# A change to a kernel

A Trainium2 kernel in raw Bass for eight cores. Each change is traced through the code before it is run; then its result is given, and at the end why.

## The inputs

From the reference program:

~~~python
D_MODEL = 1024
BATCH = 1
SEQ = 1024
DEPTH = 1
D_MIX = D_MODEL
D_ATTN = D_MIX // 2
D_CONV = D_MIX - D_ATTN
HEAD_DIM = 64
N_HEADS = D_ATTN // HEAD_DIM
CONV_GROUP = 64
N_CONV_GROUPS = D_CONV // CONV_GROUP
DILATED_CONFIGS = ((128, 1), (512, 4), (2048, 16))
BAND_BLOCK = 128
CONV_WIDTH = 3
FFN_CONV_WIDTH = 3
D_FF = 2816
EPS = 1e-6
kernel_name = "hybrid_dilated_attn_shortconv_convffn"
_drawn_inputs = setup_inputs
def setup_inputs(seed: int = 0) -> dict:
    key = jax.random.key(seed)
    ks = jax.random.split(key, 12)
    f32 = jnp.float32
    n = jax.random.normal
    d_in = 3 * D_ATTN + 3 * D_CONV
    return {
        "x": n(ks[0], (BATCH, SEQ, D_MODEL), f32),
        "norm1_g": 1.0 + 0.02 * n(ks[1], (DEPTH, D_MODEL), f32),
        "w_in": n(ks[2], (DEPTH, D_MODEL, d_in), f32) * D_MODEL ** -0.5,
        "mix_conv_w": n(ks[3], (DEPTH, CONV_WIDTH, D_CONV), f32) * CONV_WIDTH ** -0.5,
        "attn_out_g": 1.0 + 0.02 * n(ks[4], (DEPTH, D_ATTN), f32),
        "conv_out_g": 1.0 + 0.02 * n(ks[5], (DEPTH, D_CONV), f32),
        "w_out": n(ks[6], (DEPTH, D_MIX, D_MODEL), f32) * D_MIX ** -0.5,
        "norm2_g": 1.0 + 0.02 * n(ks[7], (DEPTH, D_MODEL), f32),
        "ffn_up": n(ks[8], (DEPTH, D_MODEL, 2 * D_FF), f32) * D_MODEL ** -0.5,
        "ffn_conv_w": n(ks[9], (DEPTH, FFN_CONV_WIDTH, 2 * D_FF), f32) * FFN_CONV_WIDTH ** -0.5,
        "ffn_down": n(ks[10], (DEPTH, D_FF, D_MODEL), f32) * D_FF ** -0.5,
        "final_norm_g": 1.0 + 0.02 * n(ks[11], (D_MODEL,), f32),
    }
def setup_inputs(seed=0):
    import zlib
    import numpy as np
    out = dict(_drawn_inputs(seed))
    spreads = {}
    factors = {'attn_out_g': 5.34, 'conv_out_g': 5.09, 'norm2_g': 5.042, 'final_norm_g': 2.83}
    for name, (base, spread) in spreads.items():
        noise = np.random.default_rng([zlib.crc32(name.encode()), seed]).standard_normal(out[name].shape)
        drawn = base * np.exp(spread * noise) if base else spread * noise
        out[name] = __import__('jax').numpy.asarray(drawn.astype(out[name].dtype))
    for name, factor in factors.items():
        out[name] = (out[name] * factor).astype(out[name].dtype)
    return out
~~~

## The kernel

This version passes the check below. Parts that the changes do not touch are left out, as marked.

~~~python
from contextlib import ExitStack
import concourse.bass as bass
from concourse import mybir
F32 = mybir.dt.float32
F32R = mybir.dt.float32r
ALU = mybir.AluOpType
ACT = mybir.ActivationFunctionType
P = 128
CORES = 8
EPS = 1e-6
MASKED = -1e30
HALO = 2
OWN = P + HALO
# ... lines 14 to 20 stand in the diff
GROUPS = 4
NEAR = 2 * P
LOT = P // GROUPS
SPAN = LOT + HALO
SPREAD = GROUPS * SPAN
T_HEAD = 2 * GROUPS * SPAN + 2 * SPREAD
OUT_EARLY = 6
# ... lines 28 to 33 left out
WARM_UP = 12
def key_order(S):
    far = S - NEAR
    return [GROUPS * m + g for g in range(GROUPS) for m in reversed(range(far // GROUPS))] + list(range(far, S))
def mixer_steps(NJ):
    steps = [("ss",), ("K", 0, 0), ("pick",), ("K", 0, 1), ("p", "q", 0), ("vs", 0)]
    for j in range(1, NJ):
# ... lines 41 to 47 stand in the diff
            steps.append(("vs", j))
        steps.append(("tp", b))
    steps.pop()
# ... lines 51 to 78 stand in the diff
def mlp_steps(NI):
    steps = []
    for i in range(1, NI):
        steps += [("up", i, "g"), ("up", i, "v")]
        if i >= DOWN_LAG:
            steps.append(("down", i - DOWN_LAG))
        if i == DOWN_LAG:
            steps.append(("residual",))
    steps += [("down", i) for i in range(NI - DOWN_LAG, NI - SIDED)]
    return steps + [("side", i, hf) for hf in range(2) for i in range(NI - SIDED, NI)]
# ... lines 89 to 92 left out
def ring_banks(uses):
    last = {}
    plan = {}
    for n, use in enumerate(uses):
        banks = (2, 3, 4, 5) if use[0] in ("K", "p", "cst") else range(6)
# ... lines 98 to 104 left out
def build_program(nc, head_d, xt, xo, wv, wk, wa, wb, wd, params_d, gf, bias_d, halo_bias_d, out):
    KT, _, S = xt.shape
    D = KT * P
    NT = S // P
    HALF = S // 2
    DA = wv.shape[2]
    NJ = DA // P
# ... lines 112 to 115 left out
    steps = mix_steps + proj_steps + ffn_steps
    uses = [use for use in map(ring_use, steps) if use]
    number = {use: n for n, use in enumerate(uses)}
    banks_of = ring_banks(uses)
    q_tiles = [use for use in uses if use[:2] == ("p", "q")]
    conv_tiles = [use for use in uses if use[0] == "p" and use not in q_tiles]
    a_tiles = q_tiles + conv_tiles[B_FREE:B_FREE + A_RING]
    b_tiles = conv_tiles[:B_FREE] + conv_tiles[B_FREE + A_RING:] + [use for use in uses if use[0] in ("out", "up")]
    a_order = {(what, j): n for n, (what, j) in enumerate((w, j) for w in "qcub" for j in range(NJ))}
    tps = [s for s in mix_steps if s[0] in ("tp", "tph")]
    tp_number = {s: n for n, s in enumerate(tps)}
# ... lines 127 to 133 stand in the diff
            return scope.enter_context(nc.sbuf_tensor(name, shape, dt))
        def sem(name):
            return ctx.enter_context(nc.semaphore(name))
        ident = sb("ident", [P, P])
        mean_all = sb("mean_all", [P, P])
        mean_group = sb("mean_group", [P, P])
        NPAR = KT + 5 * NJ + 3 * 2 * NI
        params = sb("params", [P, NPAR])
        g2 = params[:, 0:KT]
        attn_g = params[:, KT:KT + NJ]
# ... lines 144 to 149 left out
        eps = sb("eps", [P, 1])
# ... lines 151 to 155 left out
        mix = sb("mix", [P, KT, OWN])
        final_ss = sb("final_ss", [P, 4])
        V = sb("V", [P, NT, DA])
        with ExitStack() as mixer:
            with ExitStack() as values:
                with ExitStack() as rows:
                    x_raw = sb("x_raw", [P, X_RING, S], F32, rows)
                sum_parts = sb("sum_parts", [P, X_RING, S], F32R, values)
                x_sq = sb("x_sq", [P, 3, S], F32, values)
                wv_raw = sb("wv_raw", [P, WV_RING, DA], F32, values)
                wv_hi = sb("wv_hi", [P, WV_RING, DA], F32R, values)
# ... lines 167 to 176 stand in the diff
            p_sum = sb("p_sum", [P, HEADS + 1], F32, mixer)
            p_inv = sb("p_inv", [P, HEADS + 1], F32, mixer)
            marker = sb("marker", [P, 1], F32, mixer)
            a_ring = sb("a_ring", [P, A_RING, KT, P], F32, mixer)
            with ExitStack() as split:
                h_hi = sb("h_hi", [P, KT, S], F32R, split)
                h_lo = sb("h_lo", [P, KT, S], F32R, split)
# ... lines 184 to 191 stand in the diff
            y_sq = sb("y_sq", [P, 2, OWN], F32, mixer)
            y_r = sb("y_r", [P, OWN], F32, mixer)
            sb("wd_room", [P, WD_ROOM], F32, mixer)
            b_early = sb("b_early", [P, B_EARLY, KT, P], F32, mixer)
        b_late = sb("b_late", [P, B_LATE, KT, P])
        xm = sb("xm", [P, KT, OWN])
        h2 = sb("h2", [P, KT, OWN])
        with ExitStack() as sums:
            xm_sq = sb("xm_sq", [P, KT, OWN], F32, sums)
        h2_norm = sb("h2_norm", [P, KT, OWN])
# ... lines 202 to 215 left out
        scores = [ctx.enter_context(nc.psum_tensor(f"score{n}", [P, S], F32)) for n in range(2)]
        rest = [ctx.enter_context(nc.psum_tensor(f"bank{n}", [P, 512], F32)) for n in range(4, 8)]
        banks = [t[:, n * HALF:(n + 1) * HALF] for t in scores for n in range(2)] + [t[:, :] for t in rest]
        score = scores[0]
        turn = banks[6]
        pv_bank = banks[7]
# ... lines 222 to 236 left out
        v_by_act, v_by_dve, v_scaled = sem("v_by_act"), sem("v_by_dve"), sem("v_scaled")
# ... lines 238 to 240 left out
        ring_full, ring_drained = sem("ring_full"), sem("ring_drained")
        pads_cleared = sem("pads_cleared")
        score_full, logits_ready = sem("score_full"), sem("logits_ready")
        exps_ready, probs_ready = sem("exps_ready"), sem("probs_ready")
        halo_full, halo_logits, halo_exps, halo_probs = (sem(n) for n in ("halo_full", "halo_logits", "halo_exps", "halo_probs"))
        probT_zeroed = sem("probT_zeroed")
        turn_full, turn_drained = sem("turn_full"), sem("turn_drained")
        pv_full, o_squared, o_stat, o_r_ready, pv_drained = (
            sem(n) for n in ("pv_full", "o_squared", "o_stat", "o_r_ready", "pv_drained"))
# ... lines 250 to 261 left out
        def own(h):
            return slice(HD, P) if h % 2 else slice(0, HD)
        def group_rows(g):
            return slice(g * P // GROUPS, (g + 1) * P // GROUPS)
        def group_keys(g):
            return slice(g * FAR, (g + 1) * FAR)
        def far_place(g, start):
            start += g % 2 * (2 * P - FAR)
            return slice(start, start + FAR)
        def by_group(t):
            return t.rearrange("p (i g) -> p g i", g=GROUPS)
        def spread(t):
            return t.rearrange("p (g r) -> p g r", r=SPAN)[:, :, 0:LOT]
        HALO_COL = (GROUPS - 1) * SPAN - HALO
        T_NEAR = 2 * GROUPS * SPAN
        def turned(t):
            if t >= 2 * (GROUPS - 1):
                at = T_NEAR + (t - 2 * (GROUPS - 1)) * SPREAD
                return slice(at, at + SPREAD - HALO), slice(0, SPREAD - HALO)
            seen = {0: (0, LOT), 1: (0, SPAN + LOT), 2: (SPAN, SPAN + LOT), 3: (2 * SPAN, 3 * SPAN), 4: (2 * SPAN, 4 * SPAN - HALO),
# ... lines 282 to 287 stand in the diff
        def pieces(k):
            return k + 2
        sum_hi, sum_lo = (sum_parts[:, k % X_RING, :] for k in (KT - 3, KT - 2))
        def x_load(k, part):
            if k == 0:
                return (head_in, x_rest_in)[first_row.index(part)], 16
# ... lines 294 to 298 left out
        def _(sp):
# ... lines 300 to 313 left out
            def load_a(n):
                _, what, j = a_tiles[n]
                if n >= A_RING:
                    sp.wait_ge(ring_full, number[a_tiles[n - A_RING]] + 1)
                sp.dma_start(a_ring[:, n % A_RING], wa[a_order[what, j]]).then_inc(a_in[n % A_RING], 16)
            def load_b(n):
                if n >= B_RING:
                    sp.wait_ge(ring_full, number[b_tiles[n - B_RING]] + 1)
# ... lines 322 to 341 left out
            sp.wait_ge(v_full, NT)
            sp.wait_ge(ss_split, 1)
            sp.dma_start(bias[:], bias_d).then_inc(bias_in, 16)
            sp.dma_start(halo_prob[:], halo_bias_d).then_inc(halo_in, 16)
# ... lines 346 to 349 left out
            sp.wait_ge(ring_full, number["K", NJ - 1, 1] + 1)
# ... lines 351 to 353 left out
            sp.wait_ge(logits_ready, HEADS)
            for n in range(B_EARLY, B_RING + B_FREE):
                load_b(n)
            sp.wait_ge(ring_full, number[conv_tiles[-1]] + 1)
            sp.wait_ge(pv_full, NJ)
# ... lines 359 to 371 left out
        def _(pool):
            made = 0
            def const(ins):
                nonlocal made
                made += 1
                ins.then_inc(consts, 1)
# ... lines 378 to 388 left out
            pool.wait_ge(ring_full, number["K", 0, 0] + 1)
            for h in range(HEADS):
                pool.memset(probT[:, h, :], 0.0).then_inc(probT_zeroed, 1)
        @block.scalar
        def _(act):
            chain = 0
            def rsqrt(dst, src, done, bias):
                nonlocal chain
                chain += 1
                act.activation(dst, src, ACT.Ln, bias=bias).then_inc(act_chain, 1)
                act.wait_ge(act_chain, chain)
                act.activation(dst, dst, ACT.Exp, scale=-0.5).then_inc(done, 1)
            def split_wk(j):
                act.wait_ge(wk_in, 16 * (j + 1))
                if j >= WK_RING:
                    act.wait_ge(ring_full, number["K", j - WK_RING, 1] + 1)
                act.activation(wk_hi[:, j % WK_RING], wk_raw[:], ACT.Copy).then_inc(wk_hi_made, 1)
            def split_wd(i):
# ... lines 407 to 409 left out
                act.activation(wd_hi[:, i % WD_RING], wd_raw[:, i % WD_RING], ACT.Copy).then_inc(wd_hi_made, 1)
            act.dma_start(wv_raw[:, 0, :], wv[0]).then_inc(wv_in[0], 16)
            act.preload_act_table_set("natural_log_exp_and_others")
            for k in range(KT):
                n = k % WV_RING
                if k >= 1:
# ... lines 416 to 418 left out
                    act.activation(wv_hi[:, n, :], wv_raw[:, n, :], ACT.Copy).then_inc(wv_hi_made, 1)
                for part in (first_row if k == 0 else whole):
                    act.wait_ge(*x_load(k, part))
                    act.activation(h_hi[:, k, part], x_piece(k, part), ACT.Copy, scale=g1[:, k:k + 1]).then_inc(h_hi_made, 1)
                if k >= 3:
                    act.wait_ge(ss_summed, k - 2)
                for part in (first_row if k == 0 else whole):
                    act.activation(x_sq[:, 0 if k == 0 else 1 + k % 2, part], x_piece(k, part), ACT.Square).then_inc(x_squared, 1)
# ... lines 427 to 430 left out
            act.activation(sum_hi, x_sq[:, 0, :], ACT.Copy).then_inc(ss_hi_made, 1)
            for s in range(0, NT, 2):
                act.wait_ge(v_full, s + 1)
                act.activation(V[:, s, :], banks[s], ACT.Copy).then_inc(v_by_act, 1)
            def mlp_tile(s):
# ... lines 436 to 441 left out
                else:
                    act.wait_ge(a_made, i + 1)
                    act.activation(a_hi[:, i, :], a_full[:, i % 2, :], ACT.Copy).then_inc(a_hi_made, 1)
            for s in steps:
# ... lines 446 to 450 left out
                elif s[0] == "K":
                    _, j, hf = s
                    if hf == 0 and j < NJ - 1:
                        split_wk(j + 1)
                elif s[0] == "exp":
                    h = s[1]
                    act.wait_ge(logits_ready, h + 1)
                    rows = prob[:, h % PROB_RING, :]
                    act.activation(rows, rows, ACT.Exp, bias=m_neg[:, h:h + 1],
# ... lines 460 to 476 stand in the diff
                    act.wait_ge(probT_zeroed, h + 1)
                    act.activation(probT[:, h, T_NEAR:T_HEAD].rearrange("p (t g r) -> p t g r", t=2, r=SPAN)[:, :, :, 0:LOT],
                                   turn[:, 0:NEAR].rearrange("p (t g i) -> p t g i", t=2, g=GROUPS), ACT.Copy)
                    act.activation(probT[:, h, 0:T_NEAR].rearrange("p (g c r) -> p c g r", c=2, r=SPAN)[:, :, :, 0:LOT],
                                   turn[:, NEAR:WIDTH].rearrange("p (c g i) -> p c g i", c=2, g=GROUPS),
                                   ACT.Copy).then_inc(turn_drained, 1)
# ... lines 483 to 495 stand in the diff
                    act.activation(y[:, j % 2, :], cu[:, 2:WIDE], ACT.Copy, scale=mix_w[:, 2, j:j + 1]).then_inc(y_started, 1)
                elif s[0] == "p" and s[1] == "b":
                    j = s[2]
                    act.wait_ge(ring_drained, number[s] + 1)
                    act.activation(y_sq[:, j % 2, :], y[:, j % 2, :], ACT.Square).then_inc(y_squared, 1)
                elif s[0] == "cst":
                    j = s[1]
                    act.wait_ge(ring_full, number[s] + 1)
                    if j >= 1:
                        act.wait_ge(ring_drained, number["cst", j - 1] + 1)
                    rsqrt(y_r[:, :], banks[banks_of[s][0]][:, 0:OWN], y_r_ready, eps[:, 0:1])
                elif use and use[0] == "out":
                    d = s[1]
                    act.wait_ge(ring_drained, number[use] + 1)
                    act.activation(h2[:, d, :], xm[:, d, :], ACT.Copy, scale=g2[:, d:d + 1]).then_inc(h2_ready, 1)
                    act.activation(xm_sq[:, d, :], xm[:, d, :], ACT.Square).then_inc(xm_squared, 1)
# ... lines 512 to 521 left out
            for hf in range(2):
                act.wait_ge(down_full, hf + 1)
                squares = (h2, h2_norm)[hf].rearrange("p k t -> p (k t)")[:, 0:HALF]
                act.activation(squares, down_banks[hf], ACT.Square, scale=float(D) ** -0.5,
                               accum_out=final_ss[:, hf:hf + 1]).then_inc(final_squared, 1)
# ... lines 527 to 531 left out
            act.activation(result[:, DVE_OUT:D], result[:, DVE_OUT:D], ACT.Copy, scale=final_ss[:, 3:4]).then_inc(second_ready, 1)
# ... lines 533 to 535 left out
        def _(dve):
            chain = 0
            def link(ins):
                nonlocal chain
                chain += 1
                ins.then_inc(dve_chain, 1)
                return chain
# ... lines 543 to 551 left out
            for k in range(KT):
# ... lines 553 to 561 left out
                for m, part in enumerate(first_row if k == 0 else whole):
                    dve.wait_ge(h_hi_made, m + 1 if k == 0 else pieces(k))
                    dve.scalar_tensor_tensor(out=h_lo[:, k, part], in0=x_piece(k, part), scalar=g1[:, k:k + 1],
                                             in1=h_hi[:, k, part].bitcast(F32), op0=ALU.mult, op1=ALU.subtract).then_inc(h_made, 1)
                if k >= 1:
# ... lines 567 to 569 left out
                    dve.tensor_tensor(x_sq[:, 0, :], x_sq[:, 0, :], x_sq[:, 1 + k % 2, :], ALU.add).then_inc(ss_summed, 1)
# ... lines 571 to 573 left out
            for s in range(1, NT, 2):
                dve.wait_ge(v_full, s + 1)
                dve.tensor_copy(V[:, s, :], banks[s]).then_inc(v_by_dve, 1)
            def mlp_tile(s):
# ... lines 578 to 580 left out
                dve.wait_ge(ring_full, number[use] + 1)
# ... lines 582 to 591 left out
                for tap in (1, 0):
                    dve.wait_ge(dve_chain, made)
                    ins = dve.scalar_tensor_tensor(out=zw, in0=p[:, tap:tap + P], scalar=ffn_w[:, tap, tile:tile + 1],
# ... lines 595 to 597 left out
                ins.then_inc(ring_drained, 1)
# ... lines 599 to 601 left out
                else:
                    dve.wait_ge(silu_done, i + 1)
                    dve.wait_ge(ring_drained, number[use] + 1)
                    dve.tensor_tensor(a_full[:, n, :], act_z[:, n, :], zw, ALU.mult).then_inc(a_made, 1)
                    if i >= SPLIT_LAG:
                        split_wd(i - SPLIT_LAG)
            def add_squares(d):
# ... lines 609 to 611 left out
                dve.tensor_tensor(xm_sq[:, 0, :], xm_sq[:, 0, :], xm_sq[:, d, :], ALU.add).then_inc(squares_summed, 1)
            def low_part(i):
                dve.wait_ge(a_hi_made, i + 1)
                dve.tensor_tensor(a_lo[:, i, :], a_full[:, i % 2, :], a_hi[:, i, :].bitcast(F32),
                                  ALU.subtract).then_inc(a_lo_made, 1)
            for s in steps:
                use = ring_use(s)
                p = banks[banks_of[use][0]] if use else None
                if use and use[0] != "up":
# ... lines 621 to 628 stand in the diff
                    for k in range(KT):
                        ins = dve.scalar_tensor_tensor(out=h_own[:, k, :], in0=x_own[:, k, :], scalar=g1[:, k:k + 1],
                                                       in1=rstd[:, WIDE0:S], op0=ALU.mult, op1=ALU.mult)
                    ins.then_inc(h_own_ready, 1)
                elif s[0] == "pick":
                    diagonal = mix.rearrange("p k t -> p (k t)")[:, 0:S].rearrange("p (t q) -> p t q", q=P)
                    picked = link(dve.tensor_tensor(diagonal, rstd[:, :].rearrange("p (t q) -> p t q", q=P),
                                                    ident[:, :].unsqueeze(1).broadcast_to([P, NT, P]), ALU.mult))
                    dve.wait_ge(dve_chain, picked)
                    read_off = link(dve.tensor_reduce(rstd_col[:, :], diagonal, mybir.AxisListType.X, ALU.add))
                elif s[0] == "vs":
                    if s[1] == 0:
                        dve.wait_ge(dve_chain, read_off)
                        dve.wait_ge(v_by_act, NT // 2)
                        dve.wait_ge(v_by_dve, NT // 2)
                    for t in range(s[1] * NT // (NJ - 1), (s[1] + 1) * NT // (NJ - 1)):
                        ins = dve.tensor_scalar(V[:, t, :], V[:, t, :], rstd_col[:, t:t + 1], None, ALU.mult)
                    ins.then_inc(v_scaled, 1)
                elif s[0] == "K":
                    _, j, hf = s
                    dve.tensor_tensor(half(keys[:, j, :], hf), p, half(rstd, hf), ALU.mult).then_inc(ring_drained, 1)
                    if hf == 0 and j < NJ - 1:
                        split_wk(j + 1)
                elif s[0] == "p":
                    _, what, j = s
                    if what == "q":
                        if j == 0:
                            dve.wait_ge(dve_chain, zeroed)
# ... lines 657 to 663 stand in the diff
                    elif what == "u":
                        dve.wait_ge(ring_drained, number["p", "c", j] + 1)
                        dve.tensor_tensor(cu[:, :], p[:, 0:WIDE], c_sb[:, :], ALU.mult).then_inc(ring_drained, 1)
                    else:
                        yj = y[:, j % 2, :]
                        dve.wait_ge(y_started, j + 1)
                        for tap in (1, 0):
                            n = link(dve.scalar_tensor_tensor(out=yj, in0=cu[:, tap:tap + OWN], scalar=mix_w[:, tap, j:j + 1],
                                                              in1=yj, op0=ALU.mult, op1=ALU.add))
                            dve.wait_ge(dve_chain, n)
                        dve.tensor_tensor(yj, p[:, 0:OWN], yj, ALU.mult).then_inc(ring_drained, 1)
                elif s[0] == "cst":
                    j = s[1]
                    dve.wait_ge(y_r_ready, j + 1)
                    dve.scalar_tensor_tensor(out=mix[:, NJ + j, :], in0=y[:, j % 2, :], scalar=conv_g[:, j:j + 1],
                                             in1=y_r[:, :], op0=ALU.mult, op1=ALU.mult).then_inc(ring_drained, 1)
                elif s[0] == "qk":
                    j = s[1]
                    if j == 0:
                        dve.wait_ge(bias_in, 16)
                    dve.wait_ge(score_full, j + 1)
                    for h in (2 * j, 2 * j + 1):
                        if h >= PROB_RING:
                            dve.wait_ge(turn_full, tp_number["tp", h - PROB_RING] + 1)
                        dve.memset(marker[:, 0:1], 0.0)
                        done = link(dve.tensor_tensor_reduce(prob[:, h % PROB_RING, :], banks[h % 2], bias[:, h, :],
# ... lines 690 to 703 stand in the diff
                    dve.wait_ge(exps_ready, h + 1)
                    inverse = link(dve.reciprocal(p_inv[:, h:h + 1], p_sum[:, h:h + 1]))
                    dve.wait_ge(dve_chain, inverse)
                    rows = prob[:, h % PROB_RING, :]
# ... lines 708 to 725 stand in the diff
                    if d >= 2:
                        add_squares(d - 1)
                    if d == KT - 1:
                        add_squares(d)
                elif s[0] == "up" and s != ("up", 0, "g"):
                    if s == ("up", 0, "v"):
                        mlp_tile(("up", 0, "g"))
                    mlp_tile(s)
                    if s == ("up", 0, "v"):
                        for d in range(KT):
                            dve.tensor_tensor(h2_norm[:, d, :], h2[:, d, :], rstd2[:, :], ALU.mult).then_inc(h2_scaled, 1)
# ... lines 737 to 745 left out
            for hf in range(2):
                dve.wait_ge(final_squared, hf + 1)
                dve.tensor_tensor(half(result, hf), down_banks[hf], half(gf_row, hf), ALU.mult).then_inc(final_scaled, 1)
                if hf == 0:
                    dve.tensor_tensor(final_ss[:, 2:3], final_ss[:, 0:1], eps[:, 0:1], ALU.add).then_inc(final_first, 1)
            dve.wait_ge(final_scaled, 2)
            dve.wait_ge(final_rstd, 1)
            dve.tensor_scalar(result[:, 0:DVE_OUT], result[:, 0:DVE_OUT], final_ss[:, 3:4], None, ALU.mult).then_inc(result_ready, 1)
        @block.tensor
        def _(pe):
# ... lines 756 to 771 left out
            for k in range(KT - 1):
# ... lines 773 to 780 left out
                for t in tokens:
                    ins = pe.matmul(banks[t], h_lo[:, k, t * P:(t + 1) * P], wv_hi[:, n, :], start=False, stop=False)
                ins.then_inc(v_step, 1)
# ... lines 784 to 791 left out
            def free_ring(use):
                bank, before = banks_of[use]
                if before == "scores":
                    pe.wait_ge(logits_ready, HEADS)
# ... lines 796 to 800 left out
            def ring_tile(use, tile, rhs, ks, p, first, last):
                for k in ks:
                    if use[0] == "out" and k not in mixed:
                        if k >= NJ:
                            pe.wait_ge(ring_drained, number["cst", k - NJ] + 1)
                        else:
                            pe.wait_ge(pv_drained, k + 1)
# ... lines 808 to 812 left out
                    ins = pe.matmul(p, tile[:, k, :], rhs(k), start=first and k == ks[0], stop=last and k == ks[-1])
# ... lines 814 to 822 left out
            def out_tile(d, ks, first, last):
                use = ("out", d)
                p = free_ring(use) if first else banks[banks_of[use][0]]
                return ring_tile(use, weights(use), lambda k: mix[:, k, :], ks, p[:, 0:OWN], first, last)
            mixed = set()
            for s in steps:
                if s[0] == "ss":
# ... lines 830 to 832 left out
                    for hf in range(2):
                        pe.matmul(half(score, hf), mean_parts[:, :], half(sum_hi, hf), start=True, stop=False)
                        ins = pe.matmul(half(score, hf), mean_parts[:, :], half(sum_lo, hf), start=False, stop=True)
                    ins.then_inc(ss_full, 1)
                elif s[0] == "K":
# ... lines 838 to 841 left out
                    for k in range(KT):
                        ins = product(p, (wk_hi[:, n, k, :], wk_lo[:, n, k, :]),
                                      (half(h_hi[:, k, :], hf), half(h_lo[:, k, :], hf)), k == 0, k == KT - 1)
                    ins.then_inc(ring_full, 1)
                elif s[0] == "p":
                    p = free_ring(s)
                    pe.wait_ge(h_own_ready, 1)
                    tokens = slice(0 if s[1] in "cu" else HALO, WIDE)
                    ring_tile(s, weights(s), lambda k: h_own[:, k, tokens], range(KT), p[:, 0:WIDE - tokens.start],
                              True, True).then_inc(ring_full, 1)
                elif s[0] == "cst":
                    j = s[1]
                    p = free_ring(s)
                    pe.wait_ge(y_squared, j + 1)
                    pe.matmul(p[:, 0:OWN], mean_group[:, :], y_sq[:, j % 2, :], start=True, stop=True).then_inc(ring_full, 1)
# ... lines 857 to 888 stand in the diff
                    else:
# ... lines 890 to 901 stand in the diff
                    pe.wait_ge(turn_drained, max(tp_number[t] for t in (("tph",), ("tp", 2 * j), ("tp", 2 * j + 1))) + 1)
# ... lines 903 to 928 stand in the diff
                elif s[0] == "up":
                    _, i, what = s
                    p = free_ring(s)
                    ring_tile(s, weights(s), lambda k: (h2 if i < PLAIN else h2_norm)[:, k, :], range(KT),
                              p[:, 0:OWN], True, True).then_inc(ring_full, 1)
                elif s[0] == "down":
# ... lines 935 to 938 left out
                    if i == 0:
                        pe.wait_ge(turn_drained, len(tps))
                        pe.wait_ge(rstd2_ready, 1)
                    for hf in range(2):
                        ins = product(down_banks[hf], (a_hi[:, i, :], a_lo[:, i, :]), (half(wd_hi[:, n, :], hf), half(wd_lo[:, n, :], hf)),
                                      i == 0, False)
                    ins.then_inc(down_done, 1)
                elif s[0] == "side":
# ... lines 947 to 950 left out
                    ins = product(down_banks[hf], (a_hi[:, i, :], a_lo[:, i, :]), (half(wd_hi[:, n, :], hf), half(wd_lo[:, n, :], hf)),
                                  False, i == NI - 1)
                    if i == NI - 1:
                        ins.then_inc(down_full, 1)
                elif s[0] == "residual":
                    for d in range(KT):
                        at = d % 4 * P
                        pe.matmul(down_banks[d // 4][:, at:at + P], xm[:, d, HALO:OWN], ident[:, :], start=False, stop=False, is_transpose=True)
def position_tables(S, core, heads):
    import numpy as np
    key = P * (core + 1) - S + np.array(key_order(S))[None, :]
    far = (S - NEAR) // GROUPS
    def tables(query):
        dist = query - key
        seen = sum(((dist >= 0) & (dist <= window) & (dist % dilation == 0)).astype(np.int64)
                   for window, dilation in ((128, 1), (512, 4), (2048, 16)))
        seen = np.where((key < 0) & (query >= 0), 0, seen)
        logs = np.where(seen > 0, np.log(np.maximum(seen, 1)), MASKED)
        return np.stack([np.where(logs > MASKED, -2.0 ** -(h + 1) * dist + logs, MASKED) for h in range(heads)], 1)
    def reach(rows, places, width):
        found = np.full((*rows.shape[:-1], width), MASKED)
        for keys, at in places:
            found[..., at:at + keys.stop - keys.start] = rows[..., keys]
        left = np.ones(S, bool)
        for keys, _ in places:
            left[keys] = False
        assert rows[..., left].max() == MASKED
        return found
    group = [slice(g * far, (g + 1) * far) for g in range(GROUPS)]
# ... lines 980 to 991 stand in the diff
    import concourse.bacc as bacc
    from concourse.bass_utils import run_bass_kernel_spmd
    S, D = x.shape[1:]
    DA = attn_out_g.shape[1]
    F = ffn_down.shape[1]
    KT, NJ, NI = D // P, DA // P, F // P
    def by_column(w):
        return np.ascontiguousarray(w.reshape(KT, P, -1, P).transpose(2, 1, 0, 3))
# ... lines 1000 to 1016 left out
    for core in range(CORES):
        rows = padded[P * (core + 1):P * (core + 1) + S]
        turned = np.ascontiguousarray(rows.T[:, key_order(S)]).reshape(KT, P, S)
        bias, halo = position_tables(S, core, DA // HD)
# ... lines 1021 to 1031 left out
~~~

## The check

Each version is built for the chip and then run in the instruction-level simulator with its race detector on. The run must end, and the outputs must be finite and agree with the reference within bounds. A version can fail by a data race, a semaphore race, a deadlock, NaN or inf, wrong values, a read of memory that it has not written, or a refusal by the build. The simulator fills memory that was never written with NaN and refuses most reads of bytes that still belong to an earlier tile.

## Change 1, to the kernel above

~~~diff
--- before.py
+++ after.py
@@ -14,7 +14,7 @@
 WIDE = OWN + HALO
 HD = 64
 B_FREE = 6
-WD_ROOM = 11200
+WD_ROOM = 10900
 B_EARLY, B_LATE = 15, 6
 B_RING = B_EARLY + B_LATE
 X_RING, WV_RING, WK_RING, PROB_RING, A_RING, WD_RING = 3, 3, 2, 4, 4, 4
@@ -41,7 +41,7 @@
         a, b = 2 * j - 2, 2 * j - 1
         if j == NJ - 1:
             steps.append(("p", "q", j))
-        steps += [("K", j, 0), ("qk", j - 1), ("halo", j - 1), ("exp", a), ("exp", b), ("soft", a), ("soft", b), ("K", j, 1),
+        steps += [("K", j, 0), ("qk", j - 1), ("exp", a), ("exp", b), ("soft", a), ("soft", b), ("K", j, 1),
                   ("tp", a)]
         if j < NJ - 1:
             steps.append(("p", "q", j))
@@ -51,28 +51,14 @@
     a, b, j = 2 * NJ - 2, 2 * NJ - 1, NJ - 1
     conv = [("p", what, j) for j in range(NJ) for what in "cub"]
     fill = lambda: conv.pop(0)
-    steps += [fill(), ("qk", j), ("halo", j), ("tp", a - 1), ("exp", a), ("exp", b), fill(), ("soft", a), ("softh",), ("soft", b),
-              fill(), ("tp", a), fill(), ("tph",), ("cst", 0), fill(), ("tp", b)]
-    for j in range(NJ):
-        steps.append(("pv", j))
-        if conv:
-            steps.append(fill())
-        else:
-            steps.append(("outA", 2))
-        if conv:
-            steps.append(fill())
-        elif j == NJ - 2:
-            steps.append(("outA", 0))
-        steps.append(("as", j))
-        if j < NJ - 2:
-            steps += [fill(), ("cst", j + 1)]
-        elif j == NJ - 2:
-            steps += [("outA", 1), ("cst", j + 1)]
-    return steps + [("outA", d) for d in range(3, OUT_EARLY)]
-def out_order(d, NJ, KT):
-    first = list(range(NJ, KT - 1)) + list(range(NJ - 2))
-    rest = [NJ - 2, KT - 1]
-    return (first, rest + [NJ - 1]) if d < 2 else (first + rest, [NJ - 1])
+    steps += [fill(), ("qk", j), ("halo",), ("tp", a - 1), ("exp", a), ("exp", b), fill(), ("soft", a), ("soft", b), ("softh",),
+              fill(), ("tp", a), fill(), ("tp", b), ("cst", 0), fill(), ("tph",), fill(), ("pv", 0), ("pv", 1), fill(), ("as", 0),
+              fill(), ("as", 1), ("cst", 1), fill(), fill(), ("cst", 2), fill(), fill(), ("pv", 2), ("pv", 3), ("outA", 0), ("as", 2),
+              ("outA", 1), ("cst", 3), ("as", 3)]
+    assert NJ == 4 and not conv
+    return steps + [("outA", d) for d in range(2, OUT_EARLY)]
+def out_order(NJ, KT):
+    return list(range(NJ, KT - 1)) + list(range(NJ - 2)), [KT - 1] + list(range(NJ - 2, NJ))
 def out_steps(KT):
     steps = [("outB", d) for d in range(OUT_EARLY)]
     return steps + [("out", d) for d in range(OUT_EARLY, KT)] + [("up", 0, "g"), ("st2",), ("up", 0, "v")]
@@ -127,7 +113,8 @@
     HEADS = 2 * NJ
     FAR = (S - NEAR) // GROUPS
     WIDTH = NEAR + 2 * P
-    HALO_ROWS, HALO_WIDTH = HALO * LOT, 3 * P
+    HALO_KEY = S - P - HALF
+    HALO_TILES = range(HALO_KEY // P, HALO_KEY // P + HALF // P)
     ctx = ExitStack()
     with ctx:
         def sb(name, shape, dt=F32, scope=ctx):
@@ -167,10 +154,10 @@
                 wv_lo = sb("wv_lo", [P, WV_RING, DA], F32R, values)
             keys = sb("keys", [P, NJ, S], F32, mixer)
             queries = sb("queries", [P, NJ, P], F32, mixer)
-            q_halo = sb("q_halo", [P, NJ, HALO_ROWS], F32, mixer)
+            q_halo = sb("q_halo", [P, NJ, LOT], F32, mixer)
             bias = sb("bias", [P, HEADS, WIDTH], F32, mixer)
             probT = sb("probT", [P, HEADS, T_HEAD], F32, mixer)
-            halo_prob = sb("halo_prob", [HALO_ROWS, HALO_WIDTH], F32, mixer)
+            halo_prob = sb("halo_prob", [P, HALF], F32, mixer)
             prob = sb("prob", [P, PROB_RING, WIDTH], F32, mixer)
             m_raw = sb("m_raw", [P, HEADS + 1], F32, mixer)
             m_neg = sb("m_neg", [P, HEADS + 1], F32, mixer)
@@ -184,8 +171,8 @@
                 wk_raw = sb("wk_raw", [P, KT, P], F32, split)
                 wk_hi = sb("wk_hi", [P, WK_RING, KT, P], F32R, split)
                 wk_lo = sb("wk_lo", [P, WK_RING, KT, P], F32R, split)
-            o_sq = sb("o_sq", [P, SPREAD], F32, mixer)
-            o_r = sb("o_r", [P, SPREAD], F32, mixer)
+            o_sq = sb("o_sq", [P, 2, SPREAD], F32, mixer)
+            o_r = sb("o_r", [P, 2, SPREAD], F32, mixer)
             c_sb = sb("c_sb", [P, WIDE], F32, mixer)
             cu = sb("cu", [P, WIDE], F32, mixer)
             y = sb("y", [P, 2, OWN], F32, mixer)
@@ -282,6 +269,9 @@
                     5: (3 * SPAN - HALO, 4 * SPAN - HALO)}[t]
             at = {0: 0, 1: SPAN, 2: 3 * SPAN, 3: 4 * SPAN, 4: 5 * SPAN, 5: 7 * SPAN - HALO}[t]
             return slice(at, at + seen[1] - seen[0]), slice(*seen)
+        def values(j):
+            return pv_bank[:, j % 2 * SPREAD:(j % 2 + 1) * SPREAD]
+        o_mean = pv_bank[:, 2 * SPREAD:3 * SPREAD]
         def v_bank_free(eng, bank):
             eng.wait_ge(v_by_dve if bank % 2 else v_by_act, bank // 2 + 1)
         first_row, whole = [slice(0, FIRST), slice(FIRST, S)], [slice(0, S)]
@@ -460,17 +450,19 @@
                                    accum_out=p_sum[:, h:h + 1]).then_inc(exps_ready, 1)
                 elif s[0] == "softh":
                     act.wait_ge(halo_logits, 1)
-                    act.activation(halo_prob[:, :], halo_prob[:, :], ACT.Exp, bias=m_neg[0:HALO_ROWS, HEADS:HEADS + 1],
-                                   accum_out=p_sum[0:HALO_ROWS, HEADS:HEADS + 1]).then_inc(halo_exps, 1)
+                    act.activation(halo_prob[:, :], halo_prob[:, :], ACT.Exp, bias=m_neg[:, HEADS:HEADS + 1],
+                                   accum_out=p_sum[:, HEADS:HEADS + 1]).then_inc(halo_exps, 1)
                 elif s[0] == "tph":
                     act.wait_ge(turn_full, tp_number[s] + 1)
                     act.wait_ge(probT_zeroed, HEADS)
-                    by_query = turn[:, 0:3 * HALO_ROWS].rearrange("p (c a h) -> p h c a", c=3, a=HALO)[:, 0:HEADS]
-                    at = T_NEAR + HALO_COL
-                    act.activation(probT[:, :, at:at + HALO], by_query[:, :, 0, :], ACT.Copy)
-                    at = 4 * SPAN + LOT
-                    act.activation(probT[:, :, at:at + HALO * (SPAN + 1)].rearrange("p h (a r) -> p h r a", a=HALO)[:, :, 0:SPAN + 1:SPAN, :],
-                                   by_query[:, :, 1:3, :], ACT.Copy).then_inc(turn_drained, 1)
+                    by_head = turn[:, :].rearrange("p (c j r) -> p c j r", c=len(HALO_TILES), j=NJ)
+                    heads = probT[:, :, :].rearrange("p (j b) n -> p j b n", b=2)
+                    for c, tile in enumerate(HALO_TILES):
+                        held, seen = turned(tile)
+                        at = held.start + HALO_COL - seen.start
+                        ins = act.activation(heads[:, :, :, at:at + HALO],
+                                             by_head[:, c, :, 0:2 * HALO].rearrange("p j (b t) -> p j b t", b=2), ACT.Copy)
+                    ins.then_inc(turn_drained, 1)
                 elif s[0] == "tp":
                     h = s[1]
                     act.wait_ge(turn_full, tp_number[s] + 1)
@@ -483,13 +475,13 @@
                 elif s[0] == "pv":
                     j = s[1]
                     act.wait_ge(pv_full, j + 1)
-                    act.activation(o_sq[:, :], pv_bank[:, 0:SPREAD], ACT.Square).then_inc(o_squared, 1)
+                    act.activation(o_sq[:, j % 2, :], values(j), ACT.Square).then_inc(o_squared, 1)
                 elif s[0] == "as":
                     j = s[1]
                     act.wait_ge(o_stat, j + 1)
-                    if j >= 1:
-                        act.wait_ge(pv_drained, j)
-                    rsqrt(o_r[:, :], pv_bank[:, 256:256 + SPREAD], o_r_ready, eps[:, 0:1])
+                    if j >= 2:
+                        act.wait_ge(pv_drained, j - 1)
+                    rsqrt(o_r[:, j % 2, :], o_mean, o_r_ready, eps[:, 0:1])
                 elif s[0] == "p" and s[1] == "u":
                     j = s[2]
                     act.wait_ge(ring_drained, number[s] + 1)
@@ -621,8 +613,6 @@
                     dve.wait_ge(ring_full, number[use] + 1)
                 if s[0] == "ss":
                     zeroed = link(dve.memset(q_halo[:], 0.0))
-                    dve.wait_ge(v_by_dve, NT // 2)
-                    dve.memset(pv_bank[0:HALO_ROWS, P:HALO_WIDTH], 0.0).then_inc(pads_cleared, 1)
                     dve.wait_ge(rstd_ready, 1)
                     dve.memset(score[:, :].rearrange("p (b n) -> p b n", b=2)[:, :, NEAR:WIDTH], 0.0).then_inc(pads_cleared, 1)
                     dve.wait_ge(own_in, 16)
@@ -657,7 +647,7 @@
                         dve.tensor_scalar(queries[:, j, :].rearrange("p (g i) -> p g i", g=GROUPS), by_group(p[:, HALO:OWN]),
                                           HD ** -0.5, None, ALU.mult)
                         for h in (2 * j, 2 * j + 1):
-                            ins = dve.tensor_scalar(q_halo[own(h), j, h:h + LOT + 1:LOT], p[own(h), 0:HALO], HD ** -0.5, None, ALU.mult)
+                            ins = dve.tensor_scalar(q_halo[own(h), j, h % 2 * HALO:(h % 2 + 1) * HALO], p[own(h), 0:HALO], HD ** -0.5, None, ALU.mult)
                         ins.then_inc(ring_drained, 1)
                     elif what == "c":
                         dve.tensor_copy(c_sb[:, :], p[:, 0:WIDE]).then_inc(ring_drained, 1)
@@ -690,14 +680,14 @@
                                                              1.0, -3e38, ALU.add, ALU.max, m_raw[:, h:h + 1]))
                         dve.wait_ge(dve_chain, done)
                         dve.tensor_scalar(m_neg[:, h:h + 1], m_raw[:, h:h + 1], -1.0, None, ALU.mult).then_inc(logits_ready, 1)
-                elif s == ("halo", NJ - 1):
+                elif s[0] == "halo":
                     dve.wait_ge(halo_in, 16)
                     dve.wait_ge(halo_full, 1)
                     dve.memset(marker[:, 0:1], 0.0)
-                    done = link(dve.tensor_tensor_reduce(halo_prob[:, :], pv_bank[0:HALO_ROWS, 0:HALO_WIDTH], halo_prob[:, :], 1.0, -3e38,
-                                                         ALU.add, ALU.max, m_raw[0:HALO_ROWS, HEADS:HEADS + 1]))
+                    done = link(dve.tensor_tensor_reduce(halo_prob[:, :], pv_bank, halo_prob[:, :], 1.0, -3e38,
+                                                         ALU.add, ALU.max, m_raw[:, HEADS:HEADS + 1]))
                     dve.wait_ge(dve_chain, done)
-                    dve.tensor_scalar(m_neg[0:HALO_ROWS, HEADS:HEADS + 1], m_raw[0:HALO_ROWS, HEADS:HEADS + 1], -1.0, None,
+                    dve.tensor_scalar(m_neg[:, HEADS:HEADS + 1], m_raw[:, HEADS:HEADS + 1], -1.0, None,
                                       ALU.mult).then_inc(halo_logits, 1)
                 elif s[0] == "soft":
                     h = s[1]
@@ -708,18 +698,18 @@
                     dve.tensor_scalar(rows, rows, p_inv[:, h:h + 1], None, ALU.mult).then_inc(probs_ready, 1)
                 elif s[0] == "softh":
                     dve.wait_ge(halo_exps, 1)
-                    inverse = link(dve.reciprocal(p_inv[0:HALO_ROWS, HEADS:HEADS + 1], p_sum[0:HALO_ROWS, HEADS:HEADS + 1]))
+                    inverse = link(dve.reciprocal(p_inv[:, HEADS:HEADS + 1], p_sum[:, HEADS:HEADS + 1]))
                     dve.wait_ge(dve_chain, inverse)
-                    dve.tensor_scalar(halo_prob[:, :], halo_prob[:, :], p_inv[0:HALO_ROWS, HEADS:HEADS + 1], None,
+                    dve.tensor_scalar(halo_prob[:, :], halo_prob[:, :], p_inv[:, HEADS:HEADS + 1], None,
                                       ALU.mult).then_inc(halo_probs, 1)
                 elif s[0] == "as":
                     j = s[1]
                     dve.wait_ge(o_r_ready, j + 1)
-                    dve.scalar_tensor_tensor(out=by_group(mix[:, j, HALO:OWN]), in0=spread(pv_bank[:, 0:SPREAD]),
-                                             scalar=attn_g[:, j:j + 1], in1=spread(o_r[:, :]), op0=ALU.mult, op1=ALU.mult)
+                    dve.scalar_tensor_tensor(out=by_group(mix[:, j, HALO:OWN]), in0=spread(values(j)),
+                                             scalar=attn_g[:, j:j + 1], in1=spread(o_r[:, j % 2, :]), op0=ALU.mult, op1=ALU.mult)
                     halo = slice(HALO_COL, HALO_COL + HALO)
-                    dve.scalar_tensor_tensor(out=mix[:, j, 0:HALO], in0=pv_bank[:, halo], scalar=attn_g[:, j:j + 1],
-                                             in1=o_r[:, halo], op0=ALU.mult, op1=ALU.mult).then_inc(pv_drained, 1)
+                    dve.scalar_tensor_tensor(out=mix[:, j, 0:HALO], in0=values(j)[:, halo], scalar=attn_g[:, j:j + 1],
+                                             in1=o_r[:, j % 2, halo], op0=ALU.mult, op1=ALU.mult).then_inc(pv_drained, 1)
                 elif use and use[0] == "out":
                     d = s[1]
                     dve.tensor_tensor(xm[:, d, :], p[:, 0:OWN], x_own[:, d, HALO:WIDE], ALU.add).then_inc(ring_drained, 1)
@@ -857,32 +847,22 @@
                 elif s[0] == "qk":
                     j = s[1]
                     if j == 0:
-                        pe.wait_ge(pads_cleared, 2)
+                        pe.wait_ge(pads_cleared, 1)
                     else:
                         pe.wait_ge(logits_ready, 2 * j)
                     pe.wait_ge(ring_drained, max(number["p", "q", j], number["K", j, 1]) + 1)
-                    for h in (2 * j, 2 * j + 1):
-                        pe.matmul(banks[h % 2][:, 0:NEAR], queries[own(h), j, :], keys[own(h), j, S - NEAR:S], start=True, stop=False)
-                    for g in range(GROUPS):
-                        rows = group_rows(g)
-                        for h in (2 * j, 2 * j + 1):
-                            ins = pe.matmul(banks[h % 2][rows, far_place(g, NEAR)], queries[own(h), j, rows], keys[own(h), j, group_keys(g)],
-                                            start=False, stop=True)
+                    for seen, place in ((lambda g: slice(S - NEAR, S), lambda g: slice(0, NEAR)), (group_keys, lambda g: far_place(g, NEAR))):
+                        for g in range(GROUPS):
+                            for h in (2 * j, 2 * j + 1):
+                                ins = pe.matmul(banks[h % 2][group_rows(g), place(g)], queries[own(h), j, group_rows(g)],
+                                                keys[own(h), j, seen(g)], start=seen is not group_keys, stop=seen is group_keys)
                     ins.then_inc(score_full, 1)
                 elif s[0] == "halo":
-                    j = s[1]
-                    for a in range(HALO):
-                        rows = slice(a * LOT, (a + 1) * LOT)
-                        pe.matmul(pv_bank[rows, 0:P], q_halo[:, j, rows], keys[:, j, S - NEAR:S - P], start=j == 0, stop=False)
-                    for a in range(HALO):
-                        rows = slice(a * LOT, (a + 1) * LOT)
-                        g = GROUPS - HALO + a
-                        reach = slice(g * FAR, (g + 1) * FAR + (a == 0))
-                        at = far_place(g, P).start
-                        ins = pe.matmul(pv_bank[rows, at:at + reach.stop - reach.start], q_halo[:, j, rows], keys[:, j, reach],
-                                        start=False, stop=j == NJ - 1)
-                    if j == NJ - 1:
-                        ins.then_inc(halo_full, 1)
+                    v_bank_free(pe, 7)
+                    for j in range(NJ):
+                        ins = pe.matmul(pv_bank[group_rows(j), :], q_halo[:, j, :], keys[:, j, HALO_KEY:HALO_KEY + HALF],
+                                        start=True, stop=True)
+                    ins.then_inc(halo_full, 1)
                 elif s[0] in ("tp", "tph"):
                     if tp_number[s] == 0:
                         v_bank_free(pe, 6)
@@ -890,12 +870,12 @@
                         pe.wait_ge(turn_drained, tp_number[s])
                     if s[0] == "tph":
                         pe.wait_ge(halo_probs, 1)
-                        rows, R, chunks = halo_prob, HALO_ROWS, HALO_WIDTH // P
+                        rows, chunks = halo_prob, len(HALO_TILES)
                     else:
                         pe.wait_ge(probs_ready, s[1] + 1)
-                        rows, R, chunks = prob[:, s[1] % PROB_RING, :], P, WIDTH // P
+                        rows, chunks = prob[:, s[1] % PROB_RING, :], WIDTH // P
                     for c in range(chunks):
-                        ins = pe.transpose(turn[:, c * R:(c + 1) * R], rows[:, c * P:(c + 1) * P], ident[0:R, 0:R])
+                        ins = pe.transpose(turn[:, c * P:(c + 1) * P], rows[:, c * P:(c + 1) * P], ident[:, :])
                     ins.then_inc(turn_full, 1)
                 elif s[0] == "pv":
                     j = s[1]
@@ -903,26 +883,28 @@
                     if j == 0:
                         pe.wait_ge(v_scaled, NJ - 1)
                         pe.wait_ge(halo_logits, 1)
-                    else:
-                        pe.wait_ge(pv_drained, j)
+                    elif j >= 2:
+                        pe.wait_ge(pv_drained, j - 1)
                     order = [NT - 2, NT - 1, *range(NT - 2)]
                     for t in order:
                         held, seen = turned(t)
                         for h in (2 * j, 2 * j + 1):
-                            ins = pe.matmul(pv_bank[own(h), seen], V[:, t, h * HD:(h + 1) * HD], probT[:, h, held],
+                            ins = pe.matmul(values(j)[own(h), seen], V[:, t, h * HD:(h + 1) * HD], probT[:, h, held],
                                             start=t == order[0], stop=t == order[-1])
                     ins.then_inc(pv_full, 1)
                 elif s[0] == "as":
                     j = s[1]
                     pe.wait_ge(o_squared, j + 1)
-                    pe.matmul(pv_bank[:, 256:256 + SPREAD], mean_group[:, :], o_sq[:, :], start=True, stop=True).then_inc(o_stat, 1)
+                    if j >= 1:
+                        pe.wait_ge(o_r_ready, j)
+                    pe.matmul(o_mean, mean_group[:, :], o_sq[:, j % 2, :], start=True, stop=True).then_inc(o_stat, 1)
                 elif s[0] == "outA":
-                    out_tile(s[1], out_order(s[1], NJ, KT)[0], True, False)
+                    out_tile(s[1], out_order(NJ, KT)[0], True, False)
                 elif s[0] == "outB":
                     pe.wait_ge(pv_drained, NJ)
-                    out_tile(s[1], out_order(s[1], NJ, KT)[1], False, True).then_inc(ring_full, 1)
+                    out_tile(s[1], out_order(NJ, KT)[1], False, True).then_inc(ring_full, 1)
                 elif s[0] == "out":
-                    out_tile(s[1], sum(out_order(s[1], NJ, KT), []), True, True).then_inc(ring_full, 1)
+                    out_tile(s[1], sum(out_order(NJ, KT), []), True, True).then_inc(ring_full, 1)
                 elif s[0] == "st2":
                     pe.wait_ge(squares_summed, KT - 1)
                     pe.matmul(pv_bank[:, 0:OWN], mean_all[:, :], xm_sq[:, 0, :], start=True, stop=True).then_inc(st2_full, 1)
@@ -980,12 +962,10 @@
     own = tables(P * core + np.arange(P)[:, None]).reshape(LOT, GROUPS, heads, S).transpose(1, 0, 2, 3)
     bias = [reach(own[g], [(slice(S - NEAR, S), 0), (group[g], NEAR + g % 2 * (2 * P - far))], NEAR + 2 * P) for g in range(GROUPS)]
     rows = tables(P * core - HALO + np.arange(HALO)[:, None])
-    halo = np.zeros((HALO, LOT, 3 * P))
-    for a, extra in ((0, 1), (1, 0)):
-        g = GROUPS - HALO + a
-        keys = slice(group[g].start, group[g].stop + extra)
-        halo[a, :heads] = reach(rows[a], [(slice(S - NEAR, S - P), 0), (keys, P + g % 2 * (2 * P - far))], 3 * P)
-    return np.concatenate(bias).astype(np.float32), halo.reshape(HALO * LOT, -1).astype(np.float32)
+    at = slice(S - P - S // 2, S - P)
+    halo = np.zeros((heads // 2, LOT, S // 2))
+    halo[:, :2 * HALO] = reach(rows, [(at, 0)], S // 2).reshape(HALO, heads // 2, 2, -1).transpose(1, 2, 0, 3).reshape(heads // 2, 2 * HALO, -1)
+    return np.concatenate(bias).astype(np.float32), halo.reshape(P, -1).astype(np.float32)
 def kernel(x, norm1_g, w_in, mix_conv_w, attn_out_g, conv_out_g, w_out, norm2_g, ffn_up, ffn_conv_w, ffn_down,
            final_norm_g):
     import numpy as np
~~~

### Trace

1. The hunks, in order.
- `WD_ROOM` 11200 to 10900: 1200 bytes less before `b_early`.
- `mixer_steps`: one `("halo",)`; tail reordered as `pv 0, pv 1, ..., as 0, ..., as 1, ..., pv 2, pv 3, outA 0, as 2, outA 1, cst 3, as 3`. `out_order`: k split 4,5,6,0,1 then 7,2,3.
- `HALO_KEY`, `HALO_TILES`; `q_halo` [P,4,32], `halo_prob` [P,512]; `o_sq` and `o_r` doubled.
- `values(j)` and `o_mean` in `pv_bank`.
- ACT: `softh`, `tph`, `pv`, `as`. DVE: a pad memset and a wait go; q_halo columns, halo reduction, `as`. PE: `qk`, `halo`, transposes, `pv`, `as`, `outA/outB`.
- Host halo table.

2. Constants: S=1024, NJ=4, FAR=192, SPAN=34, SPREAD=136, T_NEAR=272. HALO_KEY=1024-128-512=384, tiles 3..6. Do the halo queries need any key outside 384..895? Local queries 894 and 895 lie in groups 2 and 3, whose far keys are 384..575 and 576..767. Their 128 window reaches back to natural 766 and 767, also groups 2 and 3. Near keys end at 895. Nothing is missed, so the host assertion in `reach` holds.

3. Table layout: reshape (2,4,2,512), transpose to (j,b,t,key), four rows inside each 32. The q_halo columns are `h % 2 * 2 ...`, so row j*32+2b+t matches. The other 28 rows have zero queries and zero bias, giving a finite exp and sum 512. `tph` targets: tile 3 has held 136, seen 68, at 168; tile 4 gives 170+32=202; tile 5 gives 236; tile 6 gives 372. Each is column 100 of the value tile, which is HALO_COL. Input and output are both [128,4,2,2]. This closes.

4. Halo matmul: `pv_bank[group_rows(j), :]`, start=True, one quadrant each, all 512 columns. Is bank 7 free? `v_bank_free(pe, 7)` waits v_by_dve >= 4, DVE's fourth odd copy. Queries and keys are covered by the `qk` 3 wait on ring_drained just before. The removed memset needs no substitute, since every column is written. `pads_cleared` now gets one increment and is awaited at 1.

5. `qk`: near matmuls with start=True go to each (g, head), then far ones with start=False. The Trainium skill's PSUM page says a starting matmul clears bits for its bank and quadrants; all near starts precede the far writes, so far columns overwrite and the memset 64-column pads stay 0. Each of banks 0 and 1 keeps one row half. This closes.

6. Fills: 4 before `cst 0` (b0 is third), 8 before `cst 1` (b1 sixth), 10 before `cst 2` (b2 ninth), 12 before `cst 3`. The list empties, so the assertion holds. `outA` 0 needs cst 0..2 and pv_drained 2; DVE does `as 1` and `cst 2` earlier. k=7, 2, 3 come in outB after pv_drained 4. `tph` is the last transpose and every `pv` waits for turn_drained 9.

7. Does anything wait for ever? `pv 2` waits pv_drained 1 from `as 0`; `pv 3` waits pv_drained 2 from `as 1`; both precede on every queue. `as 2` on ACT waits pv_drained 1. PE `as j` waits o_r_ready j, given by `as j-1`. No cycle appears in the printed lines.

8. SBUF reuse: `o_sq[j % 2]` at j=2 is rewritten after pv_full 3, which follows the `as 0` matmul on PE; matmuls finish in program order. `o_r[0]` is rewritten after pv_drained 1. Space: q_halo -512, halo_prob +512, o_sq and o_r +1088, room -1200; the sizes before `b_early` sum to 112 bytes less. Its lower neighbours after the mixer scope are left out, so nothing is drawn from that.

9. Values tiles: values(0) is columns 0:136, values(1) 136:272, o_mean 272:408. At 4 bytes that ends at 1632, all inside the one 2 KiB bank 7. Byte ranges are disjoint. Columns 134 and 135 of each tile get no value matmul, but the halo matmul wrote them, so Square reads finite data there. The start of `pv 1` clears bits only, after `pv 0` is complete, so its sums survive.

10. Is the bank guarded, rather than the bytes? Before, PE had `pe.wait_ge(pv_drained, j)` for every j >= 1. Now `elif j >= 2: pe.wait_ge(pv_drained, j - 1)`. Trip j=0: PE's last matmul does `then_inc(pv_full, 1)`. ACT passes `act.wait_ge(pv_full, 1)` and runs Square on `values(0)`, reading bank 7, all 128 partitions. On PE the next step is `("pv", 1)`, with no fill between. It waits only for turn_drained 9, already met by `pv 0`, and writes 16 matmuls into bank 7, rows 0-63 and 64-127.

11. Could another line order ACT's read against these writes? The j=1 branch has no drained wait; o_squared is awaited only in PE's `as`, later. So none does. The PSUM page says two engines on the same bank and quadrant collide even at disjoint columns, reads included, and that guarding must be by bank. The two streams start together, so overlap is expected on every ordinary schedule.

12. Other places of the same kind. `as 0` on PE waits o_squared 1 and writes o_mean, while ACT's Square of `values(1)` need not be finished. `as 1` waits o_r_ready 1 and writes o_mean, while DVE's `as 0` may be reading `values(0)`. `pv 3` needs only pv_drained 2, while ACT squares `values(2)` after pv_full 3. The earlier code alternated all three engines on this bank strictly.

13. Weighing: indices, tables, semaphore counts and bits close. The open fault is bank 7, first met when `pv 1` writes beside ACT's Square of `values(0)`. It should be reported as an unordered PSUM bank conflict; the remaining chance of a pass is that the detector compares only bytes, which are disjoint here.

Verdict before the run: it fails with a data race (chance of passing: 27 in 100).

### Result

The version failed with a data race.

~~~text
PsumBankConflict: PSUM bank conflict (core 0): Activation READ(bank7) and the earlier PE WRITE(bank7) both use PSUM bank 7, partitions 0-31, and nothing orders them: the earlier instruction is PE instruction #612 and engine Activation is only synchronized with PE instructions through #601.
Prior Instruction I-2174 :  PE Matmult out=[dt.float32@bank7_set+204:[[512, 64], [1, 34]]] in=[dt.float32@probT_set+1224:[[4352, 128], [1, 34]], dt.float32@V_set+1664:[[4096, 128], [1, 64]]] start_tensor_calc=False stop_tensor_calc=False tile_size=(128, 64) tile_position=(0, 0) 
Current Instruction I-436 : ACT Activation wait:S[pv_full]>=1 out=[dt.float32@o_sq_set:[[272, 128], [1, 136]]] in=[dt.float32@bank7_set:[[512, 128], [1, 136]], 0, 1, 0] func=ActivationFunctionType.Square  update:S[o_squared]++1
~~~

## Trying a fix

Steps 10 to 12 found this: the PE write at `bank7+204` is tile 3, head 2 of `pv 1`; the Activation read is the Square of `values(0)`. Tiles that two engines use at once on the same quadrants need separate banks; drained bank 6 can hold odd j with its own mean, which cures step 12's places and keeps the overlap.

~~~diff
--- before.py
+++ after.py
@@ -271,6 +271,7 @@
             return slice(at, at + seen[1] - seen[0]), slice(*seen)
         def values(j):
-            return pv_bank[:, j % 2 * SPREAD:(j % 2 + 1) * SPREAD]
-        o_mean = pv_bank[:, 2 * SPREAD:3 * SPREAD]
+            return (pv_bank, turn)[j % 2][:, 0:SPREAD]
+        def o_mean(j):
+            return (pv_bank, turn)[j % 2][:, SPREAD:2 * SPREAD]
         def v_bank_free(eng, bank):
             eng.wait_ge(v_by_dve if bank % 2 else v_by_act, bank // 2 + 1)
@@ -482,5 +483,5 @@
                     if j >= 2:
                         act.wait_ge(pv_drained, j - 1)
-                    rsqrt(o_r[:, j % 2, :], o_mean, o_r_ready, eps[:, 0:1])
+                    rsqrt(o_r[:, j % 2, :], o_mean(j), o_r_ready, eps[:, 0:1])
                 elif s[0] == "p" and s[1] == "u":
                     j = s[2]
@@ -898,5 +899,5 @@
                     if j >= 1:
                         pe.wait_ge(o_r_ready, j)
-                    pe.matmul(o_mean, mean_group[:, :], o_sq[:, j % 2, :], start=True, stop=True).then_inc(o_stat, 1)
+                    pe.matmul(o_mean(j), mean_group[:, :], o_sq[:, j % 2, :], start=True, stop=True).then_inc(o_stat, 1)
                 elif s[0] == "outA":
                     out_tile(s[1], out_order(NJ, KT)[0], True, False)
~~~

Within each bank the order becomes values, Square, mean, Ln, DVE read, and `pv j` waits for `pv_drained` j-1 before reuse. Bank 6 is free at `pv 1`, since `pv` waits for all nine turn drains; its transposes left columns 134 and 135 finite. `outB` waits for all four value drains before later work. No count or SBUF total changes. The move of `b_early` and left-out lines remain the risk, outweighed by the closed chains. Chance of passing: 85 in 100.

The patched version passed the check.

The run confirms that one bank for the tiles of even `j` and another for those of odd `j` satisfies the check; the patched version was not run on a chip. The patch cures the fault without a new wait and keeps the overlap of `pv 1` with the Square of `values(0)`. It gives up holding both tiles in bank 7. PE's `pe.wait_ge(o_r_ready, j)` in `as` stays, though the separate means no longer need it. The move of `b_early` was not tested alone.

## Why change 1 failed

The deciding rule is the PSUM page's in the Trainium skill: two engines may not touch one bank and quadrant at once, reads included, even at disjoint columns. The earlier kernel had the same ACT wait on `pv_full`, but `pe.wait_ge(pv_drained, j)` held `pv 1` back.

A chip would be harmed if the accesses overlap: the page measures `PSUM_COLLISION` and wrong read data (not run here).

The trace in hindsight. Steps 10 and 11 decided it, and both hold: the missing wait before `pv 1` and the per-bank rule.

Recounted and holding: 16 matmuls per `pv`, 1632 bytes, 4, 8, 10 and 12 fills, targets 168, 202, 236 and 372, and the net 112 bytes of the sizes. Step 8 set aside left-out lines on the neighbours of `b_early`.

The result settles step 13's doubt: for two engines' accesses to PSUM the detector goes by bank and partitions, not bytes.

Step 12's further pairs (`as 0` beside Square of `values(1)`, `as 1` beside DVE's read, `pv 3` beside Square of `values(2)`) are real in the code, though not run separately. In the patched version the two sides of each pair use different banks, 6 and 7, so they need no order between them.

To carry over. When a change puts two double-buffered tiles in one PSUM bank and loosens the drain wait, check that every access to the bank is ordered with every other engine's access to the same bank and quadrant, reads against reads included, not only with accesses to the same columns.
